# A change to a kernel

A Trainium2 kernel in Tile. Each change is traced through the code before it is run; then its result is given, and at the end why.

## The inputs

From the reference program:

~~~python
D_MODEL = 1024
BATCH = 1
SEQ = 1024
DEPTH = 1
A_HEADS = 8
A_HEAD_DIM = 64
A_WIDTH = A_HEADS * A_HEAD_DIM
IDX_HEADS = 8
IDX_DIM = 32
INDEX_TOPK = 256
SPARSE_Q_BLOCK = 64
N_BUCKETS = 32
MAX_DISTANCE = 128
B_HEADS = 4
B_KEY_DIM = 64
B_VAL_DIM = 128
B_KEY_WIDTH = B_HEADS * B_KEY_DIM
B_WIDTH = B_HEADS * B_VAL_DIM
GATE_RANK = 16
GATE_TEMP = 16.0
GLA_CHUNK = 64
MIX_WIDTH = A_WIDTH + B_WIDTH
PROJ_SPLITS = (A_WIDTH, A_WIDTH, A_WIDTH,
               IDX_HEADS * IDX_DIM, IDX_DIM, IDX_HEADS,
               B_KEY_WIDTH, B_KEY_WIDTH, B_WIDTH,
               GATE_RANK, B_WIDTH)
PROJ_WIDTH = 3 * A_WIDTH + IDX_HEADS * IDX_DIM + IDX_DIM + IDX_HEADS + 2 * B_KEY_WIDTH + B_WIDTH + GATE_RANK + B_WIDTH
N_GROUPS = 4
EXPERTS_PER_GROUP = 8
N_EXPERTS = N_GROUPS * EXPERTS_PER_GROUP
EXPERT_TOPK = 2
D_EXPERT = 256
EPS = 1e-6
kernel_name = "hymba_dsa_gla_hier_moe_layer"
_drawn_inputs = setup_inputs
def setup_inputs(seed: int = 0) -> dict:
    key = jax.random.key(seed)
    ks = jax.random.split(key, 20)
    f32 = jnp.float32
    nrm = lambda k, shape, scale: jax.random.normal(k, shape, f32) * scale
    return {
        "x": nrm(ks[0], (BATCH, SEQ, D_MODEL), 1.0),
        "norm1_g": 1.0 + nrm(ks[1], (DEPTH, D_MODEL), 0.01),
        "w_in": nrm(ks[2], (DEPTH, D_MODEL, PROJ_WIDTH), D_MODEL ** -0.5),
        "q_norm_g": 1.0 + nrm(ks[3], (DEPTH, A_HEAD_DIM), 0.01),
        "k_norm_g": 1.0 + nrm(ks[4], (DEPTH, A_HEAD_DIM), 0.01),
        "rel_bias": nrm(ks[5], (N_BUCKETS, A_HEADS), 0.5),
        "gla_gate_w2": nrm(ks[6], (DEPTH, GATE_RANK, B_KEY_WIDTH), GATE_RANK ** -0.5),
        "gla_gate_b": nrm(ks[7], (DEPTH, B_KEY_WIDTH), 0.1),
        "gla_out_norm_g": 1.0 + nrm(ks[8], (DEPTH, B_VAL_DIM), 0.01),
        "w_out": nrm(ks[9], (DEPTH, MIX_WIDTH, D_MODEL), MIX_WIDTH ** -0.5),
        "norm2_g": 1.0 + nrm(ks[10], (DEPTH, D_MODEL), 0.01),
        "w_router_group": nrm(ks[11], (DEPTH, D_MODEL, N_GROUPS), D_MODEL ** -0.5),
        "b_router_group": nrm(ks[12], (DEPTH, N_GROUPS), 0.01),
        "w_router_expert": nrm(ks[13], (DEPTH, D_MODEL, N_EXPERTS), D_MODEL ** -0.5),
        "b_router_expert": nrm(ks[14], (DEPTH, N_EXPERTS), 0.01),
        "w_exp_gate": nrm(ks[15], (DEPTH, N_EXPERTS, D_MODEL, D_EXPERT), D_MODEL ** -0.5),
        "w_exp_up": nrm(ks[16], (DEPTH, N_EXPERTS, D_MODEL, D_EXPERT), D_MODEL ** -0.5),
        "w_exp_down": nrm(ks[17], (DEPTH, N_EXPERTS, D_EXPERT, D_MODEL), D_EXPERT ** -0.5),
    }
def setup_inputs(seed=0):
    import zlib
    import numpy as np
    out = dict(_drawn_inputs(seed))
    spreads = {}
    factors = {'norm1_g': 2.768,
     'q_norm_g': 8.0,
     'k_norm_g': 8.0,
     'gla_out_norm_g': 4.208,
     'norm2_g': 3.089,
     'b_router_group': 4.868,
     'b_router_expert': 4.497}
    for name, (base, spread) in spreads.items():
        noise = np.random.default_rng([zlib.crc32(name.encode()), seed]).standard_normal(out[name].shape)
        drawn = base * np.exp(spread * noise) if base else spread * noise
        out[name] = __import__('jax').numpy.asarray(drawn.astype(out[name].dtype))
    for name, factor in factors.items():
        out[name] = (out[name] * factor).astype(out[name].dtype)
    return out
~~~

## The kernel

This version passes the check below. Parts that the changes do not touch are left out, as marked.

~~~python
from contextlib import ExitStack
from statistics import NormalDist
import numpy as np
import concourse.bass as bass
import concourse.tile as tile
from concourse import mybir
from concourse._compat import with_exitstack
F32 = mybir.dt.float32
F32R = mybir.dt.float32r
F16 = mybir.dt.float16
BF = mybir.dt.bfloat16
I32 = mybir.dt.int32
U8 = mybir.dt.uint8
AF = mybir.ActivationFunctionType
OP = mybir.AluOpType
AX = mybir.AxisListType
PSUM = bass.MemoryType.PSUM
DRAM = bass.MemoryType.DRAM
P = 128
S = 1024
D = 1024
NT = S // P
KC = D // P
EPS = 1e-6
QA, KA, VA, IQ, GLR, QB, KB, VB, RG = 0, 512, 1024, 1536, 2856, 1832, 2088, 2344, 2872
TOPK = 256
TARGET = 252.0
NSEARCH = 7
NEG = -1e30
MARK = -3e38
OUTSIDE = -2e38
MARK_T = -2.5e38
CAP = 96
NE = 32
WBUFS = 10
LOG_FLOOR = -21.0 * 16.0
LEVELS = (64, 32, 16, 8)
BUCKET_START = [0, 1, 2, 3, 4, 5, 6, 7, 8, 9, 10, 11, 12, 13, 14, 15, 16, 19, 21, 24, 27, 31, 35, 40, 46, 52, 59,
                67, 77, 87, 99, 113]
CF_ZQ = 0
CF_CS = CF_ZQ + 6
CF_TOK = CF_CS + 6
CF_IOTA8 = CF_TOK + NT
CF_FILL = CF_IOTA8 + 8
CF_STEP = CF_FILL + NT
CF_IDENT = CF_STEP + 4
CF_N = CF_IDENT + P
CH_TRI = 0
CH_ONE = P
CH_IOTA = 2 * P
CH_N = CH_IOTA + NE
# ... lines 52 to 71 left out
    ch = np.zeros((P, CH_N), np.float32)
# ... lines 73 to 82 left out
def layer(ctx, tc, x, norm1_g, w_in, q_norm_g, k_norm_g, rel_bias, gla_gate_w2, gla_gate_b, gla_out_norm_g, w_out,
# ... lines 84 to 86 left out
    V, A, G, T = nc.vector, nc.scalar, nc.gpsimd, nc.tensor
    def dump(name, ap):
        if name in dbg:
            nc.sync.dma_start(dbg[name], ap)
    def f32(ap):
        return ap.bitcast(F32)
    A.preload_act_table_set("natural_log_exp_and_others")
    const = ctx.enter_context(tc.tile_pool(name="const", bufs=1, side="left"))
    p_psum = ExitStack()
    psum = p_psum.enter_context(tc.tile_pool(name="psum", bufs=2, space=PSUM))
    n_mm = 3
    dram = ctx.enter_context(tc.tile_pool(name="dram", bufs=1, space=DRAM))
    def ps_pj():
        return psum.tile([P, 512], F32, tag="pj", name="pj", bufs=2)
    def ps_tp():
        return psum.tile([P, 4, P], F32, tag="tp", name="tp", bufs=2)
    def ps_mm():
        return psum.tile([P, 512], F32, tag="mm", name="mm", bufs=n_mm)
    def rsqrt(pool, y, ss, scale, bias, n, eng=None):
        e = eng or V
        u = pool.tile([P, n], F32, name="rs_u", tag=f"rs_u{n}")
        w = pool.tile([P, n], F32, name="rs_w", tag=f"rs_w{n}")
        V.tensor_scalar(u, ss, scale, bias, op0=OP.mult, op1=OP.add)
        A.activation(w, u, AF.Ln)
        A.activation(w, w, AF.Exp, scale=-0.5)
        e.tensor_tensor(u, u, w, op=OP.mult)
        e.tensor_tensor(u, u, w, op=OP.mult)
        e.tensor_scalar(u, u, -0.5, 1.5, op0=OP.mult, op1=OP.add)
        e.tensor_tensor(y, w, u, op=OP.mult)
    cf = const.tile([P, CF_N], F32, name="cf")
    nc.sync.dma_start(cf, con[:, :CF_N])
    ident = cf[:, CF_IDENT:CF_IDENT + P]
    ch = const.tile([P, CH_N], F16, name="ch")
    gm = const.tile([P, 5, P], U8, name="gm")
    g1 = const.tile([P, KC], F32, name="g1")
    gvo = const.tile([P, 1], F32, name="gvo")
    gb = const.tile([P, 2], F32, name="gb")
    w2 = const.tile([16, 256], F32, name="w2")
    gqk = const.tile([P, 1], F32, name="gqk")
    gk_ = const.tile([P, 1], F32, name="gk_")
    rstd = const.tile([P, NT], F32, name="rstd")
    nrstd = const.tile([P, NT], F32, name="nrstd")
    ssq = const.tile([P, NT], F32, name="ssq")
    glr = const.tile([P, NT, 16], F32, name="glr")
    small = const
    h2d = dram.tile([S, D + NE], F32, name="h2d")
    skew = dram.tile([8, P, 384], F32, name="skew")
    mixd = [dram.tile([P, KC, P], F32, name=f"mixd{t}") for t in range(NT)]
    rtp = ctx.enter_context(tc.tile_pool(name="rtp", bufs=1, side="left"))
    sel = rtp.tile([P, NT, NE], F16, name="sel")
    gates_k = rtp.tile([P, NT, NE], F32, name="gates_k")
    p_mask = ExitStack()
    mkp = p_mask.enter_context(tc.tile_pool(name="mkp", bufs=1, side="left"))
    maskb = mkp.tile([P, NT * (NT + 1) // 2 * P], BF, name="maskb")
    def mask(t, a=0, b=None):
        o = t * (t + 1) // 2 * P
        return maskb[:, o + a:o + ((t + 1) * P if b is None else b)]
    p_h = ExitStack()
    hp = p_h.enter_context(tc.tile_pool(name="hp", bufs=NT, side="right"))
    wp = p_h.enter_context(tc.tile_pool(name="wp", bufs=WBUFS, side="right"))
    hT = []
    p2 = ExitStack()
    gqp = p2.enter_context(tc.tile_pool(name="gqp", bufs=10, side="right"))
    p1 = ExitStack()
    scp = p1.enter_context(tc.tile_pool(name="scp", bufs=1, side="left"))
    acc = {t: scp.tile([P, (t + 1) * P], F32, name=f"acc{t}") for t in range(2, NT)}
    p1b = ExitStack()
    w1p = p1b.enter_context(tc.tile_pool(name="w1p", bufs=1, side="right"))
    idp = p1b.enter_context(tc.tile_pool(name="idp", bufs=2, side="right"))
    def load_w(pieces, pool=None, width=384):
        wh, wl = [], []
        for kk in range(0, KC, 2):
            raw = wp.tile([P, 2, 384], F32, tag="wr", name="wr", bufs=3)[:, :, :width]
            o = 0
            for c, n in pieces:
                nc.sync.dma_start(raw[:, :, o:o + n],
                                  w_in[0, kk * P:(kk + 2) * P, c:c + n].rearrange("(k p) c -> p k c", p=P))
                o += n
            for k in range(2):
                a = (pool or wp).tile([P, width], F32R, tag=f"wh{kk + k}" if pool else "wh", name="wh")
                b = (pool or wp).tile([P, width], F32R, tag=f"wl{kk + k}" if pool else "wl", name="wl")
                A.activation(a, raw[:, k], AF.Copy)
                (V if pool else G).tensor_tensor(b, raw[:, k], f32(a), op=OP.subtract)
                wh.append(a)
                wl.append(b)
        return wh, wl
    def project(t, w, width=384):
        wh, wl = w
        ps = ps_pj()
        for k in range(KC):
            hh, hl = hT[t][:, 0, k], hT[t][:, 1, k]
            T.matmul(ps[:, :width], hh, wh[k], start=(k == 0), stop=False)
            T.matmul(ps[:, :width], hh, wl[k], start=False, stop=False)
            T.matmul(ps[:, :width], hl, wh[k], start=False, stop=(k == KC - 1))
        return ps
    def prepare(t):
        xt = idp.tile([P, D], F32, name="xt", tag="big", bufs=3)
        nc.sync.dma_start(xt, x[0, t * P:(t + 1) * P])
        hT.append(hp.tile([P, 2, KC, P], F32R, name="hT", tag="hT"))
        sq = idp.tile([P, D], BF, name="sq", tag="sq", bufs=1)
        xsc = idp.tile([P, KC, P], F32, name="xsc", tag="big", bufs=3)
        for hf in range(2):
            tp = ps_tp()
            for k in range(4):
                T.transpose(tp[:, k], xt[:, (hf * 4 + k) * P:(hf * 4 + k + 1) * P], ident)
            hi, lo = (hT[t][:, i, hf * 4:hf * 4 + 4] for i in range(2))
            xs = xsc[:, hf * 4:hf * 4 + 4]
            V.tensor_tensor(xs, tp, g1[:, hf * 4:hf * 4 + 4, None].to_broadcast([P, 4, P]), op=OP.mult)
            A.activation(hi, xs, AF.Copy)
            G.tensor_tensor(lo, xs, f32(hi), op=OP.subtract)
        c = slice(t, t + 1)
        A.activation(sq, xt, AF.Square, accum_out=ssq[:, c])
        rsqrt(idp, rstd[:, c], ssq[:, c], 1.0 / D, EPS, 1)
        V.tensor_scalar(nrstd[:, c], rstd[:, c], -1.0, None, op0=OP.mult)
    with nc.allow_non_contiguous_dma("small parameter"):
        nc.sync.dma_start(g1, norm1_g[0].rearrange("(k p) -> p k", p=P))
    prepare(0)
    w_idx = load_w([(IQ, 296), (GLR, 16)], w1p, 312)
    prepare(1)
    craw = idp.tile([P, CH_N + 5 * P], F32, name="craw", tag="big", bufs=3)
    nc.sync.dma_start(craw, con[:, CF_N:CF_N + CH_N + 5 * P])
    G.tensor_copy(ch, craw[:, :CH_N])
    G.tensor_copy(gm, craw[:, CH_N:].rearrange("p (l t) -> p l t", l=5))
# ... lines 210 to 217 left out
    k4T = w1p.tile([P, S], F32R, name="k4T")
    iww = w1p.tile([P, NT, 8], F32, name="iww")
    q4Ts = {}
    def index(t):
        pj = project(t, w_idx, 312)
        pr = idp.tile([P, 312], F32, name="pr", tag="pr")
        A.activation(pr, pj[:, :312], AF.Copy, scale=rstd[:, t:t + 1])
        V.tensor_scalar(iww[:, t], pr[:, 288:296], 0.0625, None, op0=OP.mult)
        k4 = idp.tile([P, 2, 2, 32], F32R, name="k4", tag="k4")
        ikb = pr[:, None, 256:288].to_broadcast([P, 2, 32])
        V.tensor_copy(k4[:, :, 0], ikb)
        V.tensor_tensor(k4[:, :, 1], ikb, f32(k4[:, :, 0]), op=OP.subtract)
        tp = ps_tp()
        T.transpose(tp[:, 0], f32(k4.rearrange("p a b d -> p (a b d)")), ident)
        A.activation(k4T[:, t * P:(t + 1) * P], tp[:, 0], AF.Copy)
        G.tensor_copy(glr[:, t], pr[:, 296:312])
        if t < 2:
            return
        q4 = idp.tile([P, 8, 2, 2, 32], F32R, name="q4", tag="q4", bufs=1)
        iqb = pr[:, 0:256].rearrange("p (h d) -> p h d", h=8)
        for j in range(2):
            V.tensor_copy(q4[:, :, 0, j], iqb)
        for j in range(2):
            G.tensor_tensor(q4[:, :, 1, j], iqb, f32(q4[:, :, 0, 0]), op=OP.subtract)
        q4T = idp.tile([P, 8, P], F32R, name="q4T", tag="q4T", bufs=2)
        for hf in range(2):
            tp = ps_tp()
            for h in range(4):
                T.transpose(tp[:, h], f32(q4[:, hf * 4 + h].rearrange("p a b d -> p (a b d)")), ident)
            A.activation(q4T[:, hf * 4:hf * 4 + 4], tp, AF.Copy)
        q4Ts[t] = q4T
    def scores(t):
        q4T = q4Ts[t]
        L = (t + 1) * P
        for h in range(8):
            rl = idp.tile([P, S], F32, name="rl", tag="big", bufs=3)
# ... lines 254 to 264 left out
    gq, gv = {}, {}
    def qkv_load(p):
        c = p * P
        return load_w([(QB + c, P), (KB + c, P), (VB + 2 * c, P)])
    def vr_load(p):
        c = p * P
        return load_w([(VB + 2 * c + P, P), (RG + 2 * c, 2 * P)])
    def project_qkv(p, t, w):
        pj = project(t, w)
        gq[p, t] = gqp.tile([P, 384], F32, name="gq", tag="gq", bufs=10)
        A.activation(gq[p, t], pj[:, :384], AF.Copy, scale=rstd[:, t:t + 1])
    def project_vr(p, t, w):
        pj = project(t, w)
        g = gvp.tile([P, 384], F32, name="gv", tag="gv", bufs=10)
        gv[p, t] = g
        A.activation(g[:, :P], pj[:, :P], AF.Copy, scale=rstd[:, t:t + 1])
        e = g[:, P:]
        A.activation(e, pj[:, P:384], AF.Exp, scale=nrstd[:, t:t + 1])
        A.activation(e, e, AF.Ln, bias=1.0)
        A.activation(e, e, AF.Exp, scale=-1.0)
        V.scalar_tensor_tensor(e, pj[:, P:384], rstd[:, t:t + 1], e, op0=OP.mult, op1=OP.mult)
    w = qkv_load(0)
    for t in range(2, NT):
        prepare(t)
    for t in range(NT):
# ... lines 290 to 294 left out
    bkt = w1p.tile([32, 384], F32, name="bkt")
    nc.sync.dma_start(bkt, con[:32, CF_N + CH_N + 5 * P:])
    rb = w1p.tile([32, 8], F32, name="rb")
    nc.sync.dma_start(rb, rel_bias)
    for h in range(8):
        rbb = idp.tile([32, P], F32, name="rbb", tag="rbb")
        V.tensor_scalar(rbb, rb[:, h:h + 1].to_broadcast([32, P]), -1.0, None, op0=OP.mult)
        ps = ps_pj()
        T.matmul(ps[:, :384], rbb, bkt, start=True, stop=True)
        sk = idp.tile([P, 384], F32, name="sk", tag="pr")
        A.activation(sk, ps[:, :384], AF.Copy)
        nc.sync.dma_start(skew[h], sk)
    p1b.close()
    gvp = p2.enter_context(tc.tile_pool(name="gvp", bufs=1, side="right"))
    glp = p2.enter_context(tc.tile_pool(name="glp", bufs=1, side="right"))
    srp = p1.enter_context(tc.tile_pool(name="srp", bufs=2, side="left"))
    st = {n: srp.tile([P, 6], F32, name="st_" + n, bufs=1) for n in
          "s1 s2 mean sd v c lo hi clo chi num den w tmp".split()}
    gei = srp.tile([P, 6], I32, name="gei", bufs=1)
    lti = srp.tile([P, 6], I32, name="lti", bufs=1)
    for t in range(2, NT):
        j = t - 2
        m = t * P
        jk = srp.tile([P, S], F32, name="jk", tag="jk")
        A.activation(jk[:, :m], acc[t][:, :m], AF.Copy, accum_out=st["s1"][:, j:j + 1])
        jk = srp.tile([P, S], F32, name="jk", tag="jk")
# ... lines 321 to 328 left out
    V.scalar_tensor_tensor(st["lo"], st["sd"], -5.0, st["mean"], op0=OP.mult, op1=OP.add)
    V.scalar_tensor_tensor(st["hi"], st["sd"], 5.0, st["mean"], op0=OP.mult, op1=OP.add)
# ... lines 331 to 335 left out
    def search(it):
        for t in range(2, NT):
            j = t - 2
            jk = srp.tile([P, S], F32, name="jk", tag="jk")
            V.tensor_scalar(jk[:, :(t + 1) * P], acc[t], st["v"][:, j:j + 1], None, op0=OP.is_ge, op1=OP.add,
                            accum_out=st["c"][:, j:j + 1])
        V.tensor_scalar(gei, st["c"], TARGET, None, op0=OP.is_ge)
        V.tensor_scalar(lti, st["c"], TARGET, None, op0=OP.is_lt)
        V.copy_predicated(st["lo"], gei, st["v"])
        V.copy_predicated(st["clo"], gei, st["c"])
        V.copy_predicated(st["hi"], lti, st["v"])
        V.copy_predicated(st["chi"], lti, st["c"])
        if it == NSEARCH - 1:
            return
        if it == 0:
            V.tensor_scalar(st["num"], st["c"], -TARGET, None, op0=OP.add)
            V.tensor_tensor(st["num"], st["num"], cf[:, CF_CS:CF_CS + 6], op=OP.mult)
            V.tensor_tensor(st["num"], st["num"], st["sd"], op=OP.mult)
            V.tensor_tensor(st["v"], st["v"], st["num"], op=OP.add)
            V.tensor_tensor(st["v"], st["v"], st["lo"], op=OP.max)
            V.tensor_tensor(st["v"], st["v"], st["hi"], op=OP.min)
        else:
            V.tensor_scalar(st["num"], st["clo"], -TARGET, None, op0=OP.add)
            V.tensor_tensor(st["den"], st["clo"], st["chi"], op=OP.subtract)
            V.reciprocal(st["den"], st["den"])
            V.tensor_tensor(st["num"], st["num"], st["den"], op=OP.mult)
            V.tensor_tensor(st["w"], st["hi"], st["lo"], op=OP.subtract)
            V.tensor_tensor(st["w"], st["w"], st["num"], op=OP.mult)
            V.tensor_tensor(st["v"], st["lo"], st["w"], op=OP.add)
    for it in range(NSEARCH):
        search(it)
    V.tensor_scalar(gei, st["clo"], float(TOPK), None, op0=OP.is_le)
    V.copy_predicated(st["hi"], gei, st["lo"])
    V.copy_predicated(st["chi"], gei, st["clo"])
    V.tensor_scalar(st["c"], st["chi"], -1.0, float(TOPK), op0=OP.mult, op1=OP.add)
    dump("need", st["c"])
    V.tensor_scalar(st["w"], st["c"], 8.0, None, op0=OP.is_gt)
    nbad = const.tile([P, 1], F32, name="nbad")
    V.tensor_reduce(nbad, st["w"], axis=AX.X, op=OP.add)
    zero = srp.tile([P, P], F32, name="zero", tag="zero", bufs=1)
    G.memset(zero, 0.0)
    for t in range(2):
        o = t * P
        if t:
            G.memset(mask(t, 0, P), 0.0)
        G.affine_select(mask(t, o, o + P), zero, pattern=[[-1, P]], compare_op=OP.is_ge, fill=-NEG, base=0,
                        channel_multiplier=1)
    def make_mask(t):
        j = t - 2
        L = (t + 1) * P
        m8 = srp.tile([P, 8], F32, name="m8", tag="m8")
        k8 = srp.tile([P, 8], F32, name="k8", tag="k8")
        kp = srp.tile([P, 8], I32, name="kp", tag="kp")
        b1 = srp.tile([P, S], F32, name="b1", tag="jk")
        V.tensor_scalar(b1[:, :L], acc[t], st["hi"][:, j:j + 1], MARK, op0=OP.is_ge, op1=OP.mult)
        V.tensor_tensor(b1[:, :L], b1[:, :L], acc[t], op=OP.add)
        V.max(m8, b1[:, :L])
        V.memset(k8, -MARK)
        V.tensor_scalar(kp, cf[:, CF_IOTA8:CF_IOTA8 + 8], st["c"][:, j:j + 1], None, op0=OP.is_lt)
        V.copy_predicated(k8, kp, m8)
        b2 = srp.tile([P, S], F32, name="b2", tag="jk")
        V.match_replace(b2[:, :L], k8, b1[:, :L], MARK)
        V.tensor_scalar(mask(t), b2[:, :L], MARK_T, -NEG, op0=OP.is_gt, op1=OP.mult)
    for t in range(2, NT):
        make_mask(t)
    st_s = [glp.tile([P, P], F32, name=f"st_s{p}") for p in range(2)]
    at = [glp.tile([P, 2, 2, P], F32, name=f"at{i}") for i in range(1)]
    for a in at:
        G.memset(a, 0.0)
    def halves(ap, h):
        v = ap.rearrange("p a t -> p (a t)").rearrange("p (n s) -> p n s", s=2 * h)
        return v[:, :, :h], v[:, :, h:]
    def by_head():
        return [ps_mm()[:, :2 * P].rearrange("p (i t) -> p i t", i=2) for _ in range(2)]
    def gla(p, u):
        ts = (2 * u, 2 * u + 1)
        tp = ps_tp()
        for i, t in enumerate(ts):
            T.transpose(tp[:, i], gq[p, t][:, 0:P], ident)
            T.transpose(tp[:, 2 + i], gq[p, t][:, P:2 * P], ident)
        qk = glp.tile([P, 4, P], F32, name="qk", tag="qk")
        A.activation(qk, tp, AF.Copy)
        qT, kTt = qk[:, 0:2], qk[:, 2:4]
        zp = ps_tp()
        for i, t in enumerate(ts):
            T.transpose(zp[:16, 2 + i], glr[:, t], ident)
        glT = glp.tile([16, 2, P], F32, name="glT", tag="glT")
# ... lines 423 to 425 left out
        zb = glp.tile([P, 2, P], F32, name="zb", tag="zb")
        l = glp.tile([P, 2, P], F32, name="l", tag="l")
        A.activation(zb, zp[:, 0:2], AF.Identity, bias=gb[:, p:p + 1])
        A.activation(l, zb, AF.Abs)
        A.activation(l, l, AF.Exp, scale=-1.0)
        A.activation(l, l, AF.Ln, bias=1.0)
        la, lc = zb, l
        V.scalar_tensor_tensor(la, zb, 0.0, l, op0=OP.min, op1=OP.subtract)
        V.tensor_scalar(lc, la, LOG_FLOOR, None, op0=OP.max)
        b = glp.tile([P, 2, P], F32, name="b", tag="b")
        bc = glp.tile([P, 2, P], F32, name="bc", tag="bc")
# ... lines 437 to 439 left out
        dd = glp.tile([P, 6, 2, P], F32, name="dd", tag="dd")
# ... lines 441 to 447 left out
        bcv = bc.rearrange("p a t -> p (a t)").rearrange("p (n s) -> p n s", s=8)
        ddv = dd[:, 5].rearrange("p a t -> p (a t)").rearrange("p (n s) -> p n s", s=8)
        G.tensor_tensor(ddv, bcv, bcv[:, :, 3:4].to_broadcast([P, 32, 8]), op=OP.subtract)
        en = glp.tile([P, 2, P], F32, name="en", tag="en")
        A.activation(en, dd[:, 5], AF.Exp, scale=-0.0625)
        A.activation(dd, dd, AF.Exp, scale=0.0625)
        eb = glp.tile([P, 2, P], F32, name="eb", tag="eb")
        A.activation(eb, b, AF.Exp, scale=0.0625)
        el = glp.tile([P, 2], F32, name="el", tag="el")
        V.tensor_copy(el, eb[:, :, P - 1])
        for i, h in enumerate(LEVELS):
            e0, e1 = halves(dd[:, i], h)
            V.tensor_tensor(e0, halves(kTt, h)[0], e0, op=OP.mult)
            V.tensor_tensor(e1, halves(qT, h)[1], e1, op=OP.mult)
        kd, qd, qc, kc = dd[:, 4], eb, dd[:, 5], en
        V.tensor_tensor(kd, kTt, kd, op=OP.mult)
        V.tensor_tensor(qd, qT, qd, op=OP.mult)
        V.tensor_tensor(qc, qT, qc, op=OP.mult)
        V.tensor_tensor(kc, kTt, kc, op=OP.mult)
        a = at[0]
        rows = (slice(0, 64), slice(64, 128))
# ... lines 469 to 480 left out
        kt = glp.tile([P, 2, P], F32, name="kt", tag="kt")
        A.activation(kt, tk[:, 0:2], AF.Copy)
        po = by_head()
# ... lines 484 to 498 left out
        ms = glp.tile([P, 4], F32, name="ms", tag="ms")
        sq = glp.tile([P, P], F32, name="gsq", tag="gsq")
        for i in range(2):
            for h in range(2):
                A.activation(sq, po[h][:, i], AF.Square, accum_out=ms[:, 2 * i + h:2 * i + h + 1])
        rsqrt(glp, ms, ms, 1.0 / P, 64 * EPS, 4)
        o = glp.tile([P, 2, 2, P], F32, name="o", tag="o")
        for i, t in enumerate(ts):
            for h in range(2):
                V.scalar_tensor_tensor(o[:, i, h], po[h][:, i], ms[:, 2 * i + h:2 * i + h + 1],
# ... lines 509 to 513 left out
        oT = glp.tile([P, 4, P], F32, name="oT", tag="oT")
        A.activation(oT, tp, AF.Copy)
        for i, t in enumerate(ts):
            nc.sync.dma_start(mixd[t][:, 4 + 2 * p:6 + 2 * p], oT[:, 2 * i:2 * i + 2])
    w = vr_load(0)
    for t in range(NT):
        project_vr(0, t, w)
    w = qkv_load(1)
    for u in range(4):
        gla(0, u)
        project_qkv(1, 2 * u, w)
        project_qkv(1, 2 * u + 1, w)
    w = vr_load(1)
    for t in range(4):
        project_vr(1, t, w)
    nb16 = const.tile([P, 1], F16, name="nb16")
    V.tensor_copy(nb16, nbad)
    pf = ps_pj()
    T.matmul(pf[0:1, 0:1], nb16, ch[:, CH_ONE:CH_ONE + 1], start=True, stop=True)
    flag = const.tile([1, 1], I32, name="flag")
    V.tensor_copy(flag, pf[0:1, 0:1])
    rv = nc.vector.value_load(flag[0:1, 0:1], min_val=0, max_val=6 * P)
    with tc.If(rv > 0):
        for t in range(2, NT):
            m8 = srp.tile([P, 8], F32, name="fm8", tag="m8")
# ... lines 539 to 544 left out
    ap1 = p_att.enter_context(tc.tile_pool(name="ap1", bufs=1, side="left"))
    kT = [ap1.tile([P, 2, S], F32R, name="kT0", tag="kT0"), None]
    va = [ap1.tile([P, NT, P], F32, name="va0", tag="va0"), None]
    def a_load(p):
        return load_w([(QA + p * P, P), (KA + p * P, P), (VA + p * P, P)])
    qparts = {}
    def evac_att(p, t, pj, pool, tag=None):
        qk = pool.tile([P, 4, 64], F32, name="aqk", tag="aqk")
        A.activation(qk.rearrange("p h d -> p (h d)"), pj[:, :256], AF.Copy, scale=rstd[:, t:t + 1])
        A.activation(va[p % 2][:, t], pj[:, 256:384], AF.Copy, scale=rstd[:, t:t + 1])
        sq = pool.tile([P, 4, 64], F32, name="asq", tag="asq")
        A.activation(sq, qk, AF.Square)
        sm = pool.tile([P, 4], F32, name="asm", tag="asm")
        V.tensor_reduce(sm, sq, axis=AX.X, op=OP.add)
        rsqrt(pool, sm, sm, 1.0 / 64, EPS, 4)
        qk2 = pool.tile([P, 4, 2, 64], F32, name="qk2", tag="qk2")
        V.tensor_tensor(qk2, qk[:, :, None, :].to_broadcast([P, 4, 2, 64]),
                        sm[:, :, None, None].to_broadcast([P, 4, 2, 64]), op=OP.mult)
        tp = psum.tile([P, 4, P], F32, tag="po", name="po", bufs=1) if tag else ps_tp()
        for h in range(4):
            T.transpose(tp[:, h], qk2[:, h].rearrange("p a d -> p (a d)"), ident)
        qp = ap1.tile([P, 2, 2, P], F32R, name="qp", tag="qp", bufs=9)
        qparts[p, t] = qp
        A.activation(qp[:, 0], tp[:, 0:2], AF.Copy, scale=gqk)
        V.scalar_tensor_tensor(qp[:, 1], tp[:, 0:2], gqk, f32(qp[:, 0]), op0=OP.mult, op1=OP.subtract)
        dst = kT[p % 2][:, :, t * P:(t + 1) * P]
        A.activation(dst, tp[:, 2:4], AF.Copy)
        V.tensor_tensor(dst[64:128], tp[64:128, 2:4], f32(dst[64:128]), op=OP.subtract)
    wa = a_load(0)
    for u in range(4):
        gla(1, u)
        if u < 2:
            project_vr(1, 2 * u + 4, w)
            project_vr(1, 2 * u + 5, w)
        else:
            for t in range(4 * u - 8, 4 * u - 4):
                evac_att(0, t, project(t, wa), ap1, "po")
    p2.close()
    ap2 = p_att.enter_context(tc.tile_pool(name="ap2", bufs=1, side="left"))
    kT[1] = ap2.tile([P, 2, S], F32R, name="kT1")
    va[1] = ap2.tile([P, NT, P], F32, name="va1")
    atp = p_att.enter_context(tc.tile_pool(name="atp", bufs=2, side="left"))
    bts = {}
    def load_bias(p):
        bts[p] = atp.tile([P, 2, 256], F32, name="bt", tag="bt")
        for i in range(2):
            src = bass.AP(tensor=skew.tensor, offset=skew.offset + (2 * p + i) * P * 384 + 127,
                          ap=[[383, P], [1, 256]])
            nc.sync.dma_start(bts[p][:, i], src)
    def attend(p, t, keep=None):
        L = (t + 1) * P
        near = min(L, 256)
        far = L - near
        qp = qparts[p, t]
        pts = []
        for i in range(2):
            cb = atp.tile([P, 256], F32, name="cb", tag="cb")
            G.tensor_tensor(cb[:, :near], bts[p][:, i, 256 - near:], mask(t, far, L), op=OP.add)
            z = atp.tile([P, S], F32, name="z", tag="z", bufs=3)
            mx = atp.tile([P, 4], F32, name="mx", tag="mx", bufs=4)
# ... lines 605 to 618 left out
            pt = atp.tile([P, NT, P], F32, name="pt", tag="pt", bufs=3)
# ... lines 620 to 629 left out
        po = psum.tile([P, 512], F32, tag="po", name="po", bufs=1)
# ... lines 631 to 637 left out
        oa = atp.tile([P, P], F32, name="oa", tag="oa")
# ... lines 639 to 650 left out
    psum = p_psum.enter_context(tc.tile_pool(name="psum2", bufs=2, space=PSUM))
    n_mm = 2
    p6 = ExitStack()
    wop = p6.enter_context(tc.tile_pool(name="wop", bufs=1, side="right"))
    woh = [wop.tile([P, D], F32R, name=f"woh{k}") for k in range(KC)]
    wol = [wop.tile([P, D], F32R, name=f"wol{k}") for k in range(KC)]
    mxp = p_att.enter_context(tc.tile_pool(name="mxp", bufs=2, side="left"))
    g2b = mxp.tile([P, D], F32, name="g2b", bufs=1)
    g2 = mxp.tile([P, KC], F32, name="g2", bufs=1)
    wr = mxp.tile([P, KC, 36], F32, name="wr", bufs=1)
    rbias = mxp.tile([P, 36], F32, name="rbias", bufs=1)
    for k in range(KC):
        wraw = mxp.tile([P, D], F32, name="wraw", tag="xt2", bufs=3)
# ... lines 664 to 679 left out
    lacc = rtp.tile([P, 8, 4, 2, 3], F32, name="lacc")
    count = rtp.tile([P, NE], F16, name="count")
    pos = rtp.tile([P, NT, NE], F32, name="pos")
    def extend_lists(t):
# ... lines 684 to 692 left out
        free = mxp.tile([P, NE], F32, name="free", tag="free", bufs=1)
        V.tensor_scalar(free, sel[:, t], -1.0, 1.0, op0=OP.mult, op1=OP.add)
        slot = mxp.tile([P, NE], F32, name="slot", tag="slot", bufs=1)
        V.scalar_tensor_tensor(slot, free, cf[:, CF_FILL + t:CF_FILL + t + 1], pos[:, t], op0=OP.mult, op1=OP.add)
        ge = mxp.tile([P, 4, NE], F16, name="lge", tag="lge", bufs=1)
        V.tensor_tensor(ge, slot[:, None, :].to_broadcast([P, 4, NE]),
                        cf[:, CF_STEP:CF_STEP + 4, None].to_broadcast([P, 4, NE]), op=OP.is_ge)
        low = mxp.tile([P, NE], F16, name="low", tag="low", bufs=1)
        V.scalar_tensor_tensor(slot, ge[:, 1], -32.0, slot, op0=OP.mult, op1=OP.add)
        V.scalar_tensor_tensor(slot, ge[:, 2], -32.0, slot, op0=OP.mult, op1=OP.add)
        V.tensor_scalar(low, slot, 1000.0, None, op0=OP.min)
        bb = mxp.tile([P, NE, 32], F16, name="bb", tag="bb", bufs=1)
# ... lines 705 to 707 left out
        aa = mxp.tile([P, 2, 3, NE], F16, name="aa", tag="aa", bufs=1)
# ... lines 709 to 720 left out
    def last_attend(t):
        xt = xts[t] = mxp.tile([P, D], F32, name="xt2", tag="xt2", bufs=3)
        nc.sync.dma_start(xt, x[0, t * P:(t + 1) * P])
        mt = mts[t] = mxp.tile([P, KC, P], F32, name="mt", tag="mt")
        nc.sync.dma_start(mt[:, 0:3], mixd[t][:, 0:3])
        nc.sync.dma_start(mt[:, 4:8], mixd[t][:, 4:8])
        attend(3, t, mt[:, 3])
    def project_out(t):
        mt, xt = mts[t], xts[t]
        mhl = (ap1 if t % 2 else mxp).tile([P, 2, KC, P], F32R, name="mhl", tag="kT0" if t % 2 else "mhl", bufs=1)
        mh, ml = mhl[:, 0], mhl[:, 1]
        A.activation(mh, mt, AF.Copy)
        V.tensor_tensor(ml, mt, f32(mh), op=OP.subtract)
# ... lines 734 to 741 left out
    def route(t):
        x2 = xts[t]
        h2T = ap1.tile([P, KC, P], F32, name="h2T", tag="va0")
        for hf in range(2):
# ... lines 746 to 752 left out
        pr = rts[t] = psum.tile([P, 512], F32, tag="rt", name="rt", bufs=1) if t < NT - 2 else ps_pj()
        for k in range(KC):
            T.matmul(pr[:, :36], h2T[:, k], wr[:, k], start=(k == 0), stop=(k == KC - 1))
        jk = ap1.tile([P, D], BF, name="jk2", tag="qk2")
        h2 = mxp.tile([P, D + NE], F32, name="h2", tag="h2", bufs=1)
        sm = mxp.tile([P, 16], F32, name="sm", tag="sm")
        A.activation(jk, x2, AF.Square, accum_out=sm[:, 0:1])
        rsqrt(mxp, sm[:, 0:1], sm[:, 0:1], 1.0 / D, EPS, 1)
        lg = mxp.tile([P, 40], F32, name="lg", tag="lg")
# ... lines 762 to 764 left out
        m8 = mxp.tile([P, 8], F32, name="gm8", tag="gm8")
# ... lines 766 to 768 left out
        mr = mxp.tile([P, 8], F32, name="mr", tag="mr")
        V.match_replace(mr, m8, lg[:, 0:8], MARK)
        V.tensor_scalar(mr, mr, MARK_T, NEG, op0=OP.is_gt, op1=OP.mult)
        eg = mxp.tile([P, 4], F32, name="eg", tag="eg")
        A.activation(eg, lg[:, 0:4], AF.Exp, bias=sm[:, 1:2], accum_out=sm[:, 2:3])
        em = mxp.tile([P, 4, 8], F32, name="em", tag="em")
# ... lines 775 to 777 left out
        k8 = mxp.tile([P, 8], F32, name="gk8", tag="gk8")
# ... lines 779 to 781 left out
        mr2 = mxp.tile([P, NE], F32, name="mr2", tag="mr2")
# ... lines 783 to 786 left out
        ex = mxp.tile([P, NE], F32, name="ex", tag="ex")
        A.activation(ex, emf, AF.Exp, bias=sm[:, 3:4])
# ... lines 789 to 805 left out
    ewps = [p7.enter_context(tc.tile_pool(name="ewp", bufs=3, side="right"))]
    slots = [0, 0, 0, 1]
    def load_expert(e, q=nc.sync):
        pool = ewps[slots[e % 4]]
        wgu = pool.tile([P, KC, 2, 256], F32, name="wgu", tag="wgu")
        wd = pool.tile([P, 2, D], F32, name="wd", tag="wd")
        q.dma_start(wgu[:, :, 0], w_exp_gate[0, e].rearrange("(k p) f -> p k f", p=P))
        q.dma_start(wgu[:, :, 1], w_exp_up[0, e].rearrange("(k p) f -> p k f", p=P))
        q.dma_start(wd, w_exp_down[0, e].rearrange("(c p) d -> p c d", p=P))
        return wgu, wd
# ... lines 816 to 822 left out
    psum = p_psum.enter_context(tc.tile_pool(name="psum3", bufs=2, space=PSUM))
# ... lines 824 to 826 left out
    ne = rtp.tile([P, NE], F32, name="ne")
# ... lines 828 to 833 left out
    mine = rtp.tile([P, NE], I32, name="mine")
    V.tensor_scalar(mine, ne, cf[:, CF_TOK:CF_TOK + 1], None, op0=OP.is_gt)
    idx = rtp.tile([P, NE], I32, name="idx")
# ... lines 837 to 840 left out
    over = rtp.tile([1, 1], F32, name="over")
    V.tensor_reduce(over, ne[0:1], axis=AX.X, op=OP.max)
    overi = rtp.tile([1, 1], I32, name="overi")
# ... lines 844 to 846 left out
    ewps.append(p7.enter_context(tc.tile_pool(name="ewq", bufs=1, side="right")))
    exp_ = p7.enter_context(tc.tile_pool(name="exp", bufs=2, side="left"))
    spl = p7.enter_context(tc.tile_pool(name="spl", bufs=14, side="left"))
    def split_weights(wgu, wd):
        units = [wgu[:, k].rearrange("p a f -> p (a f)") for k in range(KC)]
        units += [wd[:, c, h * 512:(h + 1) * 512] for c in range(2) for h in range(2)]
        parts = []
        for i, u in enumerate(units):
            hi = spl.tile([P, 512], F32R, name="ehi", tag="ehi")
            lo = spl.tile([P, 512], F32R, name="elo", tag="elo")
            A.activation(hi, u, AF.Copy)
            (G if i % 4 == 3 else V).tensor_tensor(lo, u, f32(hi), op=OP.subtract)
            parts.append((hi, lo))
        return parts
    def split_tokens(xg, n):
        xT = exp_.tile([P, 2, KC, n], F32R, name="xT", tag="xT")
        for hf in range(2):
            tp = ps_tp()
            for k in range(4):
                T.transpose(tp[:, k, :n], xg[:n, (hf * 4 + k) * P:(hf * 4 + k + 1) * P], ident[:n, :n])
            ks = slice(hf * 4, hf * 4 + 4)
            A.activation(xT[:, 0, ks], tp[:, :, :n], AF.Copy)
            V.tensor_tensor(xT[:, 1, ks], tp[:, :, :n], f32(xT[:, 0, ks]), op=OP.subtract)
        return xT
    def three(ps, x, y, first, last):
        T.matmul(ps, x[0], y[0], start=first, stop=False)
        T.matmul(ps, x[0], y[1], start=False, stop=False)
        T.matmul(ps, x[1], y[0], start=False, stop=last)
    def up(xT, parts, gate, n):
        pu = ps_pj()
        for k in range(KC):
            three(pu[:n], (xT[:, 0, k], xT[:, 1, k]), parts[k], k == 0, k == KC - 1)
        sl = exp_.tile([P, 256], F32, name="sl", tag="sl")
        A.activation(sl[:n], pu[:n, 0:256], AF.Silu)
        V.scalar_tensor_tensor(sl[:n], sl[:n], gate, pu[:n, 256:512], op0=OP.mult, op1=OP.mult)
        return sl
    def down(sl, parts, n, store):
# ... lines 884 to 886 left out
        hTt = exp_.tile([P, 2, 2, n], F32R, name="hTt", tag="hTt")
        A.activation(hTt[:, 0], tp[:, 0:2, :n], AF.Copy)
        V.tensor_tensor(hTt[:, 1], tp[:, 0:2, :n], f32(hTt[:, 0]), op=OP.subtract)
        y = exp_.tile([P, D], F32, name="y", tag="y")
        for hf in range(2):
# ... lines 892 to 899 left out
    def fetch(e):
        xg = exp_.tile([P, D + NE], F32, name="xg", tag="xg", bufs=3)
        G.indirect_dma_start(out=xg[:CAP], out_offset=None, in_=h2d[:],
                             in_offset=bass.IndirectOffsetOnAxis(ap=idx[:CAP, e:e + 1], axis=0))
        return xg
    def store_to(e):
        def store(y):
            G.indirect_dma_start(out=out[0], out_offset=bass.IndirectOffsetOnAxis(ap=idx[:CAP, e:e + 1], axis=0),
                                 in_=y[:CAP], in_offset=None, compute_op=OP.add)
        return store
# ... lines 910 to 925 left out
    god = dram.tile([NE, P, NT], F32, name="god")
    with tc.If(nov > CAP):
        gov = exp_.tile([P, NE, NT], F32, name="gov", bufs=1)
# ... lines 929 to 932 left out
        with tc.For_i(0, NE, 1) as e:
            wgu = ewps[0].tile([P, KC, 2, 256], F32, name="wgu", tag="wgu")
            nc.sync.dma_start(wgu[:, :, 0], w_exp_gate[0, bass.ds(e, 1)].rearrange("o (k p) f -> p (o k) f", p=P))
            nc.sync.dma_start(wgu[:, :, 1], w_exp_up[0, bass.ds(e, 1)].rearrange("o (k p) f -> p (o k) f", p=P))
            wd = ewps[0].tile([P, 2, D], F32, name="wd", tag="wd")
            nc.sync.dma_start(wd, w_exp_down[0, bass.ds(e, 1)].rearrange("o (c p) d -> p (o c) d", p=P))
            parts = split_weights(wgu, wd)
            ge = exp_.tile([P, NT], F32, name="ge", tag="ge")
            nc.sync.dma_start(ge, god[bass.ds(e, 1)].rearrange("o p t -> p (o t)"))
            for t in range(NT):
                xg = exp_.tile([P, D + NE], F32, name="xg", tag="xg", bufs=3)
                nc.sync.dma_start(xg[:, :D], h2d[t * P:(t + 1) * P, :D])
                def store(y, t=t):
                    G.dma_start(out[0, t * P:(t + 1) * P], y, accum_op=OP.add)
# ... lines 947 to 949 left out
def key_chunks(t):
    L = (t + 1) * P
    if L <= 512:
        return [(0, L)]
    first = 384 if L in (640, 896) else 512
    return [(0, first), (first, L - first)]
_INS = ['x', 'norm1_g', 'w_in', 'q_norm_g', 'k_norm_g', 'rel_bias', 'gla_gate_w2', 'gla_gate_b', 'gla_out_norm_g',
        'w_out', 'norm2_g', 'w_router_group', 'b_router_group', 'w_router_expert', 'b_router_expert', 'w_exp_gate',
        'w_exp_up', 'w_exp_down']
def kernel(**inputs):
# ... lines 960 to 964 left out
    for name, a in named:
        arrays[f"in_{name}_dram"] = a
        args.append(nc.dram_tensor(f"in_{name}_dram", a.shape, mybir.dt.from_np(a.dtype), kind="ExternalInput").ap())
    args.append(nc.dram_tensor("out_0_dram", (1, S, D), F32, kind="ExternalOutput").ap())
# ... lines 969 to 973 left out
~~~

## The check

Each version is built for the chip and then run in the instruction-level simulator with its race detector on. The run must end, and the outputs must be finite and agree with the reference within bounds. A version can fail by a data race, a semaphore race, a deadlock, NaN or inf, wrong values, a read of memory that it has not written, or a refusal by the build. The simulator fills memory that was never written with NaN and refuses most reads of bytes that still belong to an earlier tile. Tile gives a tile its slot at its first write; tiles of one tag take their slots in the order in which the code first writes them, while other ready work may be reordered; a deadlock over slots is found when the kernel is built.

## Change 1, to the kernel above

~~~diff
--- before.py
+++ after.py
@@ -32,7 +32,8 @@
 MARK_T = -2.5e38
 CAP = 96
 NE = 32
-WBUFS = 10
+WBUFS = 9
+GBUFS = 9
 LOG_FLOOR = -21.0 * 16.0
 LEVELS = (64, 32, 16, 8)
 BUCKET_START = [0, 1, 2, 3, 4, 5, 6, 7, 8, 9, 10, 11, 12, 13, 14, 15, 16, 19, 21, 24, 27, 31, 35, 40, 46, 52, 59,
@@ -193,7 +194,7 @@
             xs = xsc[:, hf * 4:hf * 4 + 4]
             V.tensor_tensor(xs, tp, g1[:, hf * 4:hf * 4 + 4, None].to_broadcast([P, 4, P]), op=OP.mult)
             A.activation(hi, xs, AF.Copy)
-            G.tensor_tensor(lo, xs, f32(hi), op=OP.subtract)
+            (G if hf else V).tensor_tensor(lo, xs, f32(hi), op=OP.subtract)
         c = slice(t, t + 1)
         A.activation(sq, xt, AF.Square, accum_out=ssq[:, c])
         rsqrt(idp, rstd[:, c], ssq[:, c], 1.0 / D, EPS, 1)
@@ -203,10 +204,6 @@
     prepare(0)
     w_idx = load_w([(IQ, 296), (GLR, 16)], w1p, 312)
     prepare(1)
-    craw = idp.tile([P, CH_N + 5 * P], F32, name="craw", tag="big", bufs=3)
-    nc.sync.dma_start(craw, con[:, CF_N:CF_N + CH_N + 5 * P])
-    G.tensor_copy(ch, craw[:, :CH_N])
-    G.tensor_copy(gm, craw[:, CH_N:].rearrange("p (l t) -> p l t", l=5))
     with nc.allow_non_contiguous_dma("small parameter"):
         nc.sync.dma_start(gvo, gla_out_norm_g.rearrange("o p -> p o"))
         nc.sync.dma_start(gb, gla_gate_b[0].rearrange("(k p) -> p k", p=P))
@@ -238,7 +235,7 @@
         for j in range(2):
             V.tensor_copy(q4[:, :, 0, j], iqb)
         for j in range(2):
-            G.tensor_tensor(q4[:, :, 1, j], iqb, f32(q4[:, :, 0, 0]), op=OP.subtract)
+            V.tensor_tensor(q4[:, :, 1, j], iqb, f32(q4[:, :, 0, 0]), op=OP.subtract)
         q4T = idp.tile([P, 8, P], F32R, name="q4T", tag="q4T", bufs=2)
         for hf in range(2):
             tp = ps_tp()
@@ -271,11 +268,11 @@
         return load_w([(VB + 2 * c + P, P), (RG + 2 * c, 2 * P)])
     def project_qkv(p, t, w):
         pj = project(t, w)
-        gq[p, t] = gqp.tile([P, 384], F32, name="gq", tag="gq", bufs=10)
+        gq[p, t] = gqp.tile([P, 384], F32, name="gq", tag="gq", bufs=GBUFS)
         A.activation(gq[p, t], pj[:, :384], AF.Copy, scale=rstd[:, t:t + 1])
     def project_vr(p, t, w):
         pj = project(t, w)
-        g = gvp.tile([P, 384], F32, name="gv", tag="gv", bufs=10)
+        g = gvp.tile([P, 384], F32, name="gv", tag="gv", bufs=GBUFS)
         gv[p, t] = g
         A.activation(g[:, :P], pj[:, :P], AF.Copy, scale=rstd[:, t:t + 1])
         e = g[:, P:]
@@ -283,9 +280,13 @@
         A.activation(e, e, AF.Ln, bias=1.0)
         A.activation(e, e, AF.Exp, scale=-1.0)
         V.scalar_tensor_tensor(e, pj[:, P:384], rstd[:, t:t + 1], e, op0=OP.mult, op1=OP.mult)
-    w = qkv_load(0)
     for t in range(2, NT):
         prepare(t)
+    w = qkv_load(0)
+    craw = idp.tile([P, CH_N + 5 * P], F32, name="craw", tag="big", bufs=3)
+    nc.sync.dma_start(craw, con[:, CF_N:CF_N + CH_N + 5 * P])
+    G.tensor_copy(ch, craw[:, :CH_N])
+    G.tensor_copy(gm, craw[:, CH_N:].rearrange("p (l t) -> p l t", l=5))
     for t in range(NT):
         index(t)
         project_qkv(0, t, w)
@@ -296,14 +297,11 @@
     nc.sync.dma_start(bkt, con[:32, CF_N + CH_N + 5 * P:])
     rb = w1p.tile([32, 8], F32, name="rb")
     nc.sync.dma_start(rb, rel_bias)
-    for h in range(8):
-        rbb = idp.tile([32, P], F32, name="rbb", tag="rbb")
-        V.tensor_scalar(rbb, rb[:, h:h + 1].to_broadcast([32, P]), -1.0, None, op0=OP.mult)
-        ps = ps_pj()
-        T.matmul(ps[:, :384], rbb, bkt, start=True, stop=True)
-        sk = idp.tile([P, 384], F32, name="sk", tag="pr")
-        A.activation(sk, ps[:, :384], AF.Copy)
-        nc.sync.dma_start(skew[h], sk)
+    ps = ps_pj()
+    T.matmul(ps[:8, :384], rb, bkt, start=True, stop=True)
+    sk = w1p.tile([8, 384], F32, name="sk")
+    A.activation(sk, ps[:8, :384], AF.Copy, scale=-1.0)
+    nc.sync.dma_start(skew, sk[:, None, :].to_broadcast([8, P, 384]))
     p1b.close()
     gvp = p2.enter_context(tc.tile_pool(name="gvp", bufs=1, side="right"))
     glp = p2.enter_context(tc.tile_pool(name="glp", bufs=1, side="right"))
@@ -362,24 +360,23 @@
             V.tensor_tensor(st["w"], st["hi"], st["lo"], op=OP.subtract)
             V.tensor_tensor(st["w"], st["w"], st["num"], op=OP.mult)
             V.tensor_tensor(st["v"], st["lo"], st["w"], op=OP.add)
-    for it in range(NSEARCH):
-        search(it)
-    V.tensor_scalar(gei, st["clo"], float(TOPK), None, op0=OP.is_le)
-    V.copy_predicated(st["hi"], gei, st["lo"])
-    V.copy_predicated(st["chi"], gei, st["clo"])
-    V.tensor_scalar(st["c"], st["chi"], -1.0, float(TOPK), op0=OP.mult, op1=OP.add)
-    dump("need", st["c"])
-    V.tensor_scalar(st["w"], st["c"], 8.0, None, op0=OP.is_gt)
     nbad = const.tile([P, 1], F32, name="nbad")
-    V.tensor_reduce(nbad, st["w"], axis=AX.X, op=OP.add)
-    zero = srp.tile([P, P], F32, name="zero", tag="zero", bufs=1)
-    G.memset(zero, 0.0)
-    for t in range(2):
-        o = t * P
-        if t:
-            G.memset(mask(t, 0, P), 0.0)
-        G.affine_select(mask(t, o, o + P), zero, pattern=[[-1, P]], compare_op=OP.is_ge, fill=-NEG, base=0,
-                        channel_multiplier=1)
+    def search_end():
+        V.tensor_scalar(gei, st["clo"], float(TOPK), None, op0=OP.is_le)
+        V.copy_predicated(st["hi"], gei, st["lo"])
+        V.copy_predicated(st["chi"], gei, st["clo"])
+        V.tensor_scalar(st["c"], st["chi"], -1.0, float(TOPK), op0=OP.mult, op1=OP.add)
+        dump("need", st["c"])
+        V.tensor_scalar(st["w"], st["c"], 8.0, None, op0=OP.is_gt)
+        V.tensor_reduce(nbad, st["w"], axis=AX.X, op=OP.add)
+        zero = srp.tile([P, P], F32, name="zero", tag="zero", bufs=1)
+        G.memset(zero, 0.0)
+        for t in range(2):
+            o = t * P
+            if t:
+                G.memset(mask(t, 0, P), 0.0)
+            G.affine_select(mask(t, o, o + P), zero, pattern=[[-1, P]], compare_op=OP.is_ge, fill=-NEG, base=0,
+                            channel_multiplier=1)
     def make_mask(t):
         j = t - 2
         L = (t + 1) * P
@@ -396,8 +393,6 @@
         b2 = srp.tile([P, S], F32, name="b2", tag="jk")
         V.match_replace(b2[:, :L], k8, b1[:, :L], MARK)
         V.tensor_scalar(mask(t), b2[:, :L], MARK_T, -NEG, op0=OP.is_gt, op1=OP.mult)
-    for t in range(2, NT):
-        make_mask(t)
     st_s = [glp.tile([P, P], F32, name=f"st_s{p}") for p in range(2)]
     at = [glp.tile([P, 2, 2, P], F32, name=f"at{i}") for i in range(1)]
     for a in at:
@@ -407,13 +402,14 @@
         return v[:, :, :h], v[:, :, h:]
     def by_head():
         return [ps_mm()[:, :2 * P].rearrange("p (i t) -> p i t", i=2) for _ in range(2)]
-    def gla(p, u):
+    stage = {}
+    def gla1(p, u):
         ts = (2 * u, 2 * u + 1)
         tp = ps_tp()
         for i, t in enumerate(ts):
             T.transpose(tp[:, i], gq[p, t][:, 0:P], ident)
             T.transpose(tp[:, 2 + i], gq[p, t][:, P:2 * P], ident)
-        qk = glp.tile([P, 4, P], F32, name="qk", tag="qk")
+        qk = glp.tile([P, 4, P], F32, name="qk", tag="qk", bufs=2)
         A.activation(qk, tp, AF.Copy)
         qT, kTt = qk[:, 0:2], qk[:, 2:4]
         zp = ps_tp()
@@ -437,7 +433,7 @@
         for i in range(2):
             V.tensor_tensor_scan(b[:, i], la[:, i], la[:, i], 0.0, op0=OP.add, op1=OP.bypass)
             V.tensor_tensor_scan(bc[:, i], lc[:, i], lc[:, i], 0.0, op0=OP.add, op1=OP.bypass)
-        dd = glp.tile([P, 6, 2, P], F32, name="dd", tag="dd")
+        dd = glp.tile([P, 6, 2, P], F32, name="dd", tag="dd", bufs=2)
         for i, h in enumerate(LEVELS):
             b0, b1 = halves(b, h)
             d0, d1 = halves(dd[:, i], h)
@@ -448,12 +444,12 @@
         bcv = bc.rearrange("p a t -> p (a t)").rearrange("p (n s) -> p n s", s=8)
         ddv = dd[:, 5].rearrange("p a t -> p (a t)").rearrange("p (n s) -> p n s", s=8)
         G.tensor_tensor(ddv, bcv, bcv[:, :, 3:4].to_broadcast([P, 32, 8]), op=OP.subtract)
-        en = glp.tile([P, 2, P], F32, name="en", tag="en")
+        en = glp.tile([P, 2, P], F32, name="en", tag="en", bufs=2)
         A.activation(en, dd[:, 5], AF.Exp, scale=-0.0625)
         A.activation(dd, dd, AF.Exp, scale=0.0625)
-        eb = glp.tile([P, 2, P], F32, name="eb", tag="eb")
+        eb = glp.tile([P, 2, P], F32, name="eb", tag="eb", bufs=2)
         A.activation(eb, b, AF.Exp, scale=0.0625)
-        el = glp.tile([P, 2], F32, name="el", tag="el")
+        el = glp.tile([P, 2], F32, name="el", tag="el", bufs=2)
         V.tensor_copy(el, eb[:, :, P - 1])
         for i, h in enumerate(LEVELS):
             e0, e1 = halves(dd[:, i], h)
@@ -464,6 +460,10 @@
         V.tensor_tensor(qd, qT, qd, op=OP.mult)
         V.tensor_tensor(qc, qT, qc, op=OP.mult)
         V.tensor_tensor(kc, kTt, kc, op=OP.mult)
+        stage[p, u] = dd, qd, qc, kc, kd, el
+    def gla2(p, u):
+        ts = (2 * u, 2 * u + 1)
+        dd, qd, qc, kc, kd, el = stage.pop((p, u))
         a = at[0]
         rows = (slice(0, 64), slice(64, 128))
         for lv in range(5):
@@ -502,7 +502,7 @@
             for h in range(2):
                 A.activation(sq, po[h][:, i], AF.Square, accum_out=ms[:, 2 * i + h:2 * i + h + 1])
         rsqrt(glp, ms, ms, 1.0 / P, 64 * EPS, 4)
-        o = glp.tile([P, 2, 2, P], F32, name="o", tag="o")
+        o = glp.tile([P, 4, P], F32, name="o", tag="qk", bufs=2).rearrange("p (i h) d -> p i h d", i=2)
         for i, t in enumerate(ts):
             for h in range(2):
                 V.scalar_tensor_tensor(o[:, i, h], po[h][:, i], ms[:, 2 * i + h:2 * i + h + 1],
@@ -511,21 +511,41 @@
         for i in range(2):
             for h in range(2):
                 T.transpose(tp[:, 2 * i + h], o[:, i, h], ident)
-        oT = glp.tile([P, 4, P], F32, name="oT", tag="oT")
+        oT = glp.tile([P, 4, P], F32, name="oT", tag="qk", bufs=2)
         A.activation(oT, tp, AF.Copy)
         for i, t in enumerate(ts):
             nc.sync.dma_start(mixd[t][:, 4 + 2 * p:6 + 2 * p], oT[:, 2 * i:2 * i + 2])
     w = vr_load(0)
-    for t in range(NT):
+    gla1(0, 0)
+    for t in range(4):
         project_vr(0, t, w)
+    search(0)
+    for t in range(4, NT):
+        project_vr(0, t, w)
+    search(1)
     w = qkv_load(1)
+    gla1(0, 1)
     for u in range(4):
-        gla(0, u)
+        gla2(0, u)
         project_qkv(1, 2 * u, w)
         project_qkv(1, 2 * u + 1, w)
+        if u < 2:
+            search(2 * u + 2)
+            search(2 * u + 3)
+            gla1(0, u + 2)
+        elif u == 2:
+            search(6)
+            search_end()
+    gla1(1, 0)
+    make_mask(2)
+    make_mask(3)
+    make_mask(4)
     w = vr_load(1)
     for t in range(4):
         project_vr(1, t, w)
+    gla1(1, 1)
+    for t in range(5, NT):
+        make_mask(t)
     nb16 = const.tile([P, 1], F16, name="nb16")
     V.tensor_copy(nb16, nbad)
     pf = ps_pj()
@@ -563,22 +583,24 @@
         tp = psum.tile([P, 4, P], F32, tag="po", name="po", bufs=1) if tag else ps_tp()
         for h in range(4):
             T.transpose(tp[:, h], qk2[:, h].rearrange("p a d -> p (a d)"), ident)
-        qp = ap1.tile([P, 2, 2, P], F32R, name="qp", tag="qp", bufs=9)
+        qp = ap1.tile([P, 2, 2, P], F32R, name="qp", tag="qp", bufs=8)
         qparts[p, t] = qp
         A.activation(qp[:, 0], tp[:, 0:2], AF.Copy, scale=gqk)
         V.scalar_tensor_tensor(qp[:, 1], tp[:, 0:2], gqk, f32(qp[:, 0]), op0=OP.mult, op1=OP.subtract)
         dst = kT[p % 2][:, :, t * P:(t + 1) * P]
         A.activation(dst, tp[:, 2:4], AF.Copy)
         V.tensor_tensor(dst[64:128], tp[64:128, 2:4], f32(dst[64:128]), op=OP.subtract)
-    wa = a_load(0)
     for u in range(4):
-        gla(1, u)
+        gla2(1, u)
         if u < 2:
             project_vr(1, 2 * u + 4, w)
             project_vr(1, 2 * u + 5, w)
-        else:
-            for t in range(4 * u - 8, 4 * u - 4):
-                evac_att(0, t, project(t, wa), ap1, "po")
+            gla1(1, u + 2)
+        if u == 1:
+            w = a_load(0)
+        if u:
+            for t in range(3 * u - 3, min(3 * u, NT)):
+                evac_att(0, t, project(t, w), ap1, "po")
     p2.close()
     ap2 = p_att.enter_context(tc.tile_pool(name="ap2", bufs=1, side="left"))
     kT[1] = ap2.tile([P, 2, S], F32R, name="kT1")
~~~

### Trace

1. Hunks in order.
- `WBUFS` 10→9, and new `GBUFS = 9`: tags `wh`, `wl`, `gq`, `gv`.
- `prepare`: the `lo` half 0 moves from G to V. `index`: the `q4` low part moves to V.
- `craw`, `ch` and `gm` load after all `prepare` calls, and `qkv_load(0)` also moves after them.
- Skew bias: eight matmuls become one [8,384] matmul, with `sk` in `w1p` and one broadcast DMA into `skew`.
- The search tail becomes `search_end`; `make_mask` calls are spread out.
- `gla` is split into `gla1` and `gla2` through `stage`. `qk`, `dd`, `en`, `eb`, `el` get `bufs=2`; `o` and `oT` move to tag `qk`.
- A new interleaved schedule; `qp` 9→8; `a_load(0)` moves inside the last loop, with `evac_att` in groups of three.

2. V operands. In `prepare`, `xs`, `f32(hi)` and `lo` are SBUF [P,4,P]. In `index`, `iqb` and `q4` are SBUF. VectorE may read and write SBUF, and F32R outputs from V already exist (`V.tensor_copy(k4[:, :, 0], ikb)`). Both inputs start at partition 0, so the differing-quadrant hazard in the Trainium skill's VectorE page is not met.

3. `craw` has 288+640 = 928 floats, 3712 B, inside the 4096 B of tag `big`. Who reads `ch` or `gm` before the new place? The printed `ch` read is the `nb16` matmul, far later, and nothing printed in `prepare` or `index` names either. Lines 210-217 are partly left out. `gm` is a const tile for the GLA part, after `p1b.close()`.

4. Skew. The old result: `rbb` [32,128] holds -rb[:,h] in every column, so all 128 rows of `skew[h]` equal -(rb[:,h]·bkt). The new one: `T.matmul(ps[:8, :384], rb, bkt)` has K=32, M=8, N=384 (1536 B, one bank), and the evacuation has `scale=-1.0`. Row h is then copied to 128 DRAM rows by `sk[:, None, :].to_broadcast([8, P, 384])`. The source's dim 0 is the 8 partitions and the repeat is a step of 0 inside the row. The Trainium skill's DMA page lets a source repeat and forbids only a destination naming an element twice; here each of 8·128·384 elements is named once. The leading 8 limits it to 8 engines, which is speed only.
   `load_bias` reads 127+383p+c: its maximum is 127+48641+255 = 49023, below 49152. The same rows are read as before, all written.
   Is `sk` overwritten after `p1b.close()`? It is a pool tile, and its release depends on the DMA that reads it.

5. `gq` slots (9). gq[0,0..7] take 8 and gq[1,0] takes the ninth. gq[1,1] needs gq[0,0], whose readers are `gla1(0,0)` and at the latest `gla2(0,0)`, both written before `project_qkv(1, 0, w)`. At u=1, gq[1,2] and gq[1,3] need [0,1] and [0,2]: `gla2(0,1)` precedes. At u=3, [1,6] and [1,7] need [0,5] and [0,6], freed by `gla2(0,2)` and `gla2(0,3)`. No cycle.
   `gv`: eight, then gv[1,0] is ninth; gv[1,1..3] take slots whose readers ended in the p=0 loop. The four later ones come after `gla2(1,0)`; also free.

6. Weights. One load takes 8 of 9 slots per tag. Each load is written after the last projection with the previous weights: `qkv_load(1)` after eight `project_vr(0,·)`, `vr_load(1)` after eight `project_qkv(1,·)`, `a_load(0)` at u=1 after `project_vr(1, 7, w)`. Each wait thus has an earlier releaser. Does `w` still mean the right thing? At u=0 and the start of u=1 it is the vr load; after `w = a_load(0)` only `evac_att` reads it. Ranges: u=1 gives 0-2, u=2 gives 3-5, u=3 gives 6-7, all eight tiles.

7. `stage` lifetimes with two slots. Order: gla1(0,0), gla1(0,1), gla2(0,0), gla1(0,2), gla2(0,1), gla1(0,3), gla2(0,2), gla2(0,3), gla1(1,0), gla1(1,1), gla2(1,0), gla1(1,2), gla2(1,1), gla1(1,3), gla2(1,2), gla2(1,3). At most two pairs are live, and every third `dd`, `en`, `eb` or `el` follows the pop of the oldest. Every pop has its key.
   Tag `qk`: printed reads of `qT` and `kTt` all lie in `gla1`, so both slots are free when `gla2` takes `o`, then `oT`. `o` is read by the transposes before `oT` is evacuated. Both are 2048 B, and `(i h)` with i=2 gives the old [P,2,2,P] view.
   Parts of `gla` are left out; `stage` carries dd, qd, qc, kc, kd, el, and no printed `gla2` line needs another `gla1` name.

8. Search and masks. `search(0)` to `search(6)` run in order 0; 1; 2,3; 4,5; 6, then `search_end()` at u=2. `make_mask` for 2-4 and 5-7 follows, before the `nb16` copy and the `tc.If`. `nbad` is written in `search_end` before `V.tensor_copy(nb16, nbad)`. The masks for t=0,1 are also there. `acc`, `hi` and `c` are not changed in between. `jk` has two slots, and each `make_mask` takes b1 then b2: unchanged.

9. Space. The glp phase gains qk 2048 + dd 6144 + en 1024 + eb 1024 + el one 32 B unit, and loses o and oT 4096, wh/wl 3072, gq/gv 3072: net +32 B.
   Beside `ap1` the drop of one `qp` (2·2·128·4 = 2048 B) makes it net -2016 B against a version that fitted.
   Beside scp+srp the sum is const ≈3.8, rtp ≈3.9, mask 9.2, scp 16.9, srp ≈9.5, hp 65.5, wr 9.2, wh/wl 27.6, gq 13.8, gv 13.8, glp ≈30.4 thousand bytes, about 203.6 thousand against about 212,800. `ap1`'s printed tags sum to about 32.8 thousand against 26.4 for scp+srp, so this phase has more room than one that already fitted with 2016 B more.
   Phase 1: sk 1536 - rbb 1024 - 3072 - 1536, smaller.

10. `qp` with 8 slots: pair 0 fills all eight. `evac_att(1,t)` needs `attend(0,t)` to be done with qparts[0,t]. The lines of the left-out loop (639-650) are not printed, so the order cannot be settled; with the attend first, eight suffice.

11. PSUM: pj 2 + tp 2 + mm 3 + po 1 = 8 banks, unchanged. `evac_att` at u=1 uses `po` before any `attend`, with kT0 and va0 in the already open `ap1`.

12. Weighing: no printed line yields a fault. The riskiest new access is `o`/`oT` in the two `qk` slots while staged data is live, closed by `stage[p, u] = dd, qd, qc, kc, kd, el`, which keeps no `qk` view. What remains is the unseen attend/evac order under eight `qp` slots, which could be a deadlock. The forecast is that the version passes.

Verdict before the run: it passes the check (chance of passing: 82 in 100).

### Result

The version passed the check.

## Why change 1 passed

A near version deadlocked:

~~~text
DeadlockException: Deadlock detected!
Tile wh_3650 (needed by I-3652, InstActivation from kernel.py::169) is waiting for a slot of tag 'wh' (without tag= or offset=, a tile's tag is its name) of pool 'wp' (bufs=9); all of that tag's slots are held by wh_2962, wh_2966, wh_2973, wh_2977, wh_2984, wh_2988, wh_2995, wh_2999, wh_3646.
Tile wr_3678 (needed by I-3679, InstDMACopy from kernel.py::163) is waiting for a slot of tag 'wr' (without tag= or offset=, a tile's tag is its name) of pool 'wp' (bufs=3); all of that tag's slots are held by wr_3642, wr_3654, wr_3666.
[cut]
~~~

From that version to this one:

~~~diff
--- before.py
+++ after.py
@@ -591,5 +591,4 @@
         A.activation(dst, tp[:, 2:4], AF.Copy)
         V.tensor_tensor(dst[64:128], tp[64:128, 2:4], f32(dst[64:128]), op=OP.subtract)
-    wa = a_load(0)
     for u in range(4):
         gla2(1, u)
@@ -598,6 +597,9 @@
             project_vr(1, 2 * u + 5, w)
             gla1(1, u + 2)
-        for t in range(2 * u, 2 * u + 2):
-            evac_att(0, t, project(t, wa), ap1, "po")
+        if u == 1:
+            w = a_load(0)
+        if u:
+            for t in range(3 * u - 3, min(3 * u, NT)):
+                evac_att(0, t, project(t, w), ap1, "po")
     p2.close()
     ap2 = p_att.enter_context(tc.tile_pool(name="ap2", bufs=1, side="left"))
~~~

The easiest place to break was the handover of the nine `wh` and nine `wl` slots from `vr_load(1)` to `a_load(0)`. One `load_w` takes eight of each, so two weight sets cannot be live together.

In this version `project_vr(1, 2 * u + 4, w)` and `project_vr(1, 2 * u + 5, w)` at `u == 1` are the last readers of the vr set. Only after them does the code reach `if u == 1:` / `w = a_load(0)`, and `evac_att` follows under `if u:`. Each old slot is therefore released by work that needs no new weight.

The near version ran `evac_att(0, t, project(t, wa), ap1, "po")` for t = 0 and 1 already at `u = 0`, ahead of the projections of tiles 6 and 7 with the old set. Its message lists eight older `wh` tiles, likely the vr set, plus `wh_3646`, likely the first of `a_load(0)`. `wh_3650` waits for a tenth slot. The three held `wr` tiles are the load queue backed up behind it.

The closing link is cut from the message. Likely the two early projections hold or precede the two `pj` slots that the old projections need. The early load alone is not fatal: the kernel before the change also had `wa = a_load(0)` before its loop, and was protected by using `wa` only from `u = 2`. The rule comes from the code's slot counts, the stated tile order and the message.

On a chip. No chip run of this version is shown, and a pass in the simulator leaves that open.

The trace in hindsight. Step 6 decided the case: eight slots per load out of nine, each load written after the last projection with the previous set, and `evac_att` ranges 0-2, 3-5 and 6-7. That is the order the near version broke. Step 12 ranked the `o`/`oT` slots as riskiest; step 7 had closed them by the printed lines.

The byte changes in step 9 recount to 10272 gained and 10240 lost, net +32 B. Its totals are estimates that include partly hidden pools. Step 10 rested on the left-out attend and evacuation order under eight `qp` slots; the pass settles that no deadlock arises there. Step 7 relied on no hidden `gla2` line needing another `gla1` name, and the pass settles that too.

To carry over. When weight loads share a tag with room for only one set, and each reader takes the whole set as `project` does, check that the last reader of the old set is written before the first reader of the new set, not merely where the load call stands.
